# Row standard deviation of an 8192 by 8192 fp32 matrix

A Trainium2 kernel in Tile, and a series of changes to it. Each change is traced through the code, then its result is given.

The sync engine loads 30 groups of two rows per partition into three buffers of 64 KiB per partition, `x0` to `x2`, then four tail rows per partition. For the first 29 groups the vector engine writes row sums to `s_all` and the scalar engine writes sums of squares to `q_all`, 27 groups in a `Fori` loop and two unrolled. For each group of the loop the tensor engine waits on `lane` and gives the scalar loop a `token`; for all 29 groups it raises `free` for the refills once both engines have finished the group. The last group and the tail rows are split by columns between scalar activations and `bn_stats`; the variances of all rows but the tail row loaded last pass through tensor-engine transposes into PSUM, that last row through a vector transpose, before `Sqrt` and the stores. All of this runs in one critical section and is ordered by hand-written semaphore counts.

## The reference

~~~python
import numpy as np
def setup_inputs():
    return {
        "x": np.random.randn(8192, 8192).astype(np.float32),
    }
def reference(x: np.ndarray) -> np.ndarray:
    return np.std(x, axis=1)
import numpy as _np_drawn
_drawn = setup_inputs
def setup_inputs():
    _np_drawn.random.seed(6380020)
    return _drawn()
~~~

## The kernel

This version passes the check below.

~~~python
from contextlib import ExitStack
import concourse.bass as bass
import concourse.tile as tile
from concourse import bass_utils, mybir
from concourse._compat import with_exitstack
FP32 = mybir.dt.float32
ACTF = mybir.ActivationFunctionType
ALU = mybir.AluOpType
@with_exitstack
def kernel_body(
    ctx: ExitStack,
    tc: tile.TileContext,
    x: bass.AP,
    out: bass.AP,
):
    ctx.enter_context(tc.tile_critical(sync_engine=mybir.EngineType.Pool))
    nc = tc.nc
    P = nc.NUM_PARTITIONS
    R, C = x.shape
    N = float(C)
    F = nc.vector.BN_STATS_FMAX
    SD = nc.vector.BN_STATS_DIM
    AX = mybir.AxisListType.X
    TR = 4
    G = (R // P - TR) // 2
    B0 = 2 * (G - 1)
    T0 = 2 * G * P
    xg = x[0:T0, :].rearrange("(g p j) m -> g p (j m)", g=G, p=P, j=2)
    xt_rows = x[T0:R, :].rearrange("(t p) m -> t p m", p=P)
    out_g = out[0:T0].rearrange("(g q) -> g q", q=2 * P)
    out_t = out[T0:R].rearrange("(t p) -> t p", p=P)
    out_l = out[T0:T0 + P].rearrange("(b i) -> b i", b=4)
    ACT_ROW = 3072
    N_D = float(C - ACT_ROW)
    H = C // 2
    pieces = [(3072, 768), (1536, 1024), (1024, 0), (1024, 512), (512, 0), (512, 0), (256, 0), (256, 0)]
    def sb(name, shape, dt=FP32):
        return ctx.enter_context(nc.sbuf_tensor(name, shape, dt))[:]
    def sem(name):
        return ctx.enter_context(nc.semaphore(name))
    NBUF = 3
    buf = [sb(f"x{i}", [P, 2 * C]) for i in range(NBUF)]
    dump = sb("dump", [P, C], mybir.dt.uint8)
    s_all = sb("s_all", [P, 2 * G + TR])
    q_all = sb("q_all", [P, 2 * G + TR])
    half = sb("half", [P, 2])
    agg = sb("agg", [P, 2 * G + TR - 1 - B0, 2])
    ident = sb("ident", [P, P])
    cinv = sb("cinv", [P, 1])
    nd = sb("nd", [P, 1])
    vN = sb("vN", [P, 2 * G])
    m2 = sb("m2", [P, 2 * G])
    u, w, uq, wq = (sb(n, [P, TR]) for n in ("u", "w", "uq", "wq"))
    t3 = sb("t3", [P, TR - 1])
    warm = sb("warm", [P, 1])
    fin = sb("fin", [P, 33])
    tr = sb("tr", [P, 32])
    std_l = sb("std_l", [P, 32])
    std_t = sb("std_t", [TR - 1, P])
    std_g = sb("std_g", [G, P, 2])
    n_act = sum(1 for _, a in pieces if a)
    n_bn = sum(-(-(n - a) // F) for n, a in pieces)
    tri = sb("tri", [P, 3 * n_act + n_bn * SD])
    q_p = sb("q_p", [P, n_act])
    m_p = sb("m_p", [P, n_act])
    bns = [sb(f"bn{i}", [P, (C - ACT_ROW) // F * SD]) for i in range(2)]
    ps_t = ctx.enter_context(nc.psum_tensor("ps_t", [TR - 1, P], FP32))[:]
    ps_g = ctx.enter_context(nc.psum_tensor("ps_g", [G, 2, P], FP32))[:]
    class Line:
        def __init__(self, eng, name):
            self.eng, self.sem, self.n = eng, sem(name), 0
        def did(self, ins):
            ins.then_inc(self.sem, 1)
            self.n += 1
            return self.n
        def need(self, line, n):
            self.eng.wait_ge(line.sem, n)
    V = Line(nc.vector, "v")
    A = Line(nc.scalar, "a")
    Q = Line(nc.gpsimd, "q")
    T = Line(nc.tensor, "t")
    free, token, row_done, squared = sem("free"), sem("token"), sem("row_done"), sem("squared")
    lane = [sem(f"lane{i}") for i in range(NBUF)]
    NT = 4 + len(pieces)
    tail = [sem(f"tail{i}") for i in range(NT)]
    done_g, done_t, done_l = sem("done_g"), sem("done_t"), sem("done_l")
    def landed(g):
        return lane[g % NBUF], 16 * (g // NBUF + 1 + (g % NBUF == 0))
    xl, xa, xb = (buf[k % NBUF] for k in (G - 1, G, G + 1))
    for eng in (nc.vector, nc.scalar):
        eng.addr_align(128, offset=0, max_nops=0)
    def load(dst, src, s):
        nc.sync.dma_start(out=dst, in_=src).then_inc(s, 16)
    load(buf[0][:16], xg[0][:16], lane[0])
    load(buf[0][16:], xg[0][16:], lane[0])
    for g in range(1, G):
        if g >= NBUF:
            nc.sync.wait_ge(free, g - NBUF + 1)
        load(buf[g % NBUF], xg[g], lane[g % NBUF])
    nc.sync.wait_ge(free, G - NBUF + 1)
    for i, t in enumerate((1, 2)):
        load(xa[:, i * C:(i + 1) * C], xt_rows[t], tail[i])
    nc.sync.wait_ge(free, G - NBUF + 2)
    for h in range(2):
        load(xb[:, h * H:(h + 1) * H], xt_rows[3][:, h * H:(h + 1) * H], tail[2 + h])
    c0 = 0
    for i, (n, _) in enumerate(pieces):
        load(xb[:, C + c0:C + c0 + n], xt_rows[0][:, c0:c0 + n], tail[4 + i])
        c0 += n
    def q_op(op, *args, **kw):
        Q.need(Q, Q.n)
        return Q.did(op(*args, **kw))
    q_warm = Q.did(nc.gpsimd.memset(warm, 1.0))
    Q.did(nc.gpsimd.memset(ident, 1.0))
    q_ident = q_op(nc.gpsimd.affine_select, out=ident, in_=ident, compare_op=ALU.is_equal,
                   fill=0.0, base=0, pattern=[[-1, P]], channel_multiplier=1)
    Q.did(nc.gpsimd.memset(cinv, 1.0 / N))
    Q.did(nc.gpsimd.memset(nd, N_D))
    for j, a in enumerate(a for _, a in pieces if a):
        Q.did(nc.gpsimd.memset(tri[:, 3 * j:3 * j + 1], float(a)))
    Q.did(nc.gpsimd.memset(fin, 0.0))
    v_group = []
    for g in range(G - 1):
        nc.vector.wait_ge(*landed(g))
        v_group.append(V.did(nc.vector.reduce_sum(
            out=s_all[:, 2 * g:2 * g + 2],
            in_=buf[g % NBUF].rearrange("p (j m) -> p j m", j=2), axis=AX)))
    def squash(src, n, func, acc, scale=1.0):
        A.need(A, A.n)
        return nc.scalar.activation(out=dump[:, 0:n], in_=src, func=func, scale=scale, accum_out=acc)
    LOOPS = (G - 1) // NBUF
    A.need(Q, q_warm)
    A.did(nc.scalar.activation(out=warm, in_=warm, func=ACTF.Sqrt))
    with nc.scalar.Fori(0, LOOPS * 2 * NBUF, 2 * NBUF) as col:
        for b in range(NBUF):
            nc.scalar.wait_ge(token, 1)
            nc.scalar.nop().then_inc(token, -1)
            for j in range(2):
                squash(buf[b][:, j * C:(j + 1) * C], C, ACTF.Square,
                       q_all[:, bass.ds(col + (2 * b + j), 1)]).then_inc(row_done, 1)
                nc.scalar.wait_ge(row_done, 1)
                nc.scalar.nop().then_inc(row_done, -1)
            nc.scalar.nop().then_inc(squared, 1)
    a_group = {}
    for g in range(LOOPS * NBUF, G - 1):
        nc.scalar.wait_ge(*landed(g))
        for j in range(2):
            a_group[g] = A.did(squash(buf[g % NBUF][:, j * C:(j + 1) * C], C, ACTF.Square,
                                      q_all[:, 2 * g + j:2 * g + j + 1]))
    a_groups = A.n
    for g in range(G - 1):
        if g < LOOPS * NBUF:
            nc.tensor.wait_ge(*landed(g))
            nc.tensor.nop().then_inc(token, 1)
        T.need(V, v_group[g])
        if g in a_group:
            T.need(A, a_group[g])
        else:
            nc.tensor.wait_ge(squared, g + 1)
        nc.tensor.nop().then_inc(free, 1)
    def bn_cols(bn, k, src):
        n = src.shape[1]
        for d0 in range(0, n, F):
            V.did(nc.vector.bn_stats(out=bn[:, k * SD:(k + 1) * SD], in_=src[:, d0:min(n, d0 + F)]))
            k += 1
        return k
    def aggregated(out_ap, bn):
        V.need(V, V.n)
        return V.did(nc.vector.bn_aggr(out=out_ap, in_=bn))
    def shared(r, parts):
        bn = bns[r % 2]
        k = 0
        for i, (src, arrived) in enumerate(parts):
            a = ACT_ROW // len(parts)
            qa, sa = (q_all[:, r:r + 1], s_all[:, r:r + 1]) if i == 0 else (half[:, 1:2], half[:, 0:1])
            nc.scalar.wait_ge(*arrived)
            A.did(squash(src[:, 0:a], a, ACTF.Square, qa))
            A.did(squash(src[:, 0:a], a, ACTF.Copy, sa))
            nc.vector.wait_ge(*arrived)
            k = bn_cols(bn, k, src[:, a:src.shape[1]])
        aggregated(agg[:, r - B0, :], bn)
    def joined(out_ap, r0, r1):
        n = r1 - r0
        ndb = nd.to_broadcast((P, n))
        cb = cinv.to_broadcast((P, n))
        dm, dv = agg[:, r0 - B0:r1 - B0, 0], agg[:, r0 - B0:r1 - B0, 1]
        u_, w_ = uq[:, 0:n], wq[:, 0:n]
        q_op(nc.gpsimd.tensor_mul, u_, dm, dm)
        q_op(nc.gpsimd.tensor_add, u_, u_, dv)
        q_op(nc.gpsimd.tensor_mul, u_, u_, ndb)
        q_op(nc.gpsimd.tensor_add, u_, u_, q_all[:, r0:r1])
        q_op(nc.gpsimd.tensor_mul, w_, dm, ndb)
        q_op(nc.gpsimd.tensor_add, w_, w_, s_all[:, r0:r1])
        q_op(nc.gpsimd.tensor_mul, w_, w_, w_)
        q_op(nc.gpsimd.tensor_mul, w_, w_, cb)
        return q_op(nc.gpsimd.tensor_sub, out_ap, u_, w_)
    def v_op(op, *args, **kw):
        V.need(V, V.n)
        return V.did(op(*args, **kw))
    last = landed(G - 1)
    V.need(A, a_groups)
    v_op(nc.vector.scalar_tensor_tensor, out=m2[:, 0:B0], in0=s_all[:, 0:B0], scalar=1.0 / N,
         in1=s_all[:, 0:B0], op0=ALU.mult, op1=ALU.mult)
    v_op(nc.vector.tensor_sub, vN[:, 0:B0], q_all[:, 0:B0], m2[:, 0:B0])
    shared(B0, [(xl[:, 0:C], last)])
    shared(B0 + 1, [(xl[:, C:2 * C], last)])
    a_pair = A.n
    shared(2 * G, [(xa[:, 0:C], (tail[0], 16))])
    V.need(A, a_pair)
    dm, dv = agg[:, 0:2, 0], agg[:, 0:2, 1]
    u_, w_ = u[:, 0:2], w[:, 0:2]
    v_op(nc.vector.tensor_mul, u_, dm, dm)
    v_op(nc.vector.tensor_add, u_, u_, dv)
    v_op(nc.vector.scalar_tensor_tensor, out=u_, in0=u_, scalar=N_D, in1=q_all[:, B0:2 * G],
         op0=ALU.mult, op1=ALU.add)
    V.did(nc.vector.scalar_tensor_tensor(out=w_, in0=dm, scalar=N_D, in1=s_all[:, B0:2 * G],
                                         op0=ALU.mult, op1=ALU.add))
    v_op(nc.vector.scalar_tensor_tensor, out=w_, in0=w_, scalar=1.0 / N, in1=w_,
         op0=ALU.mult, op1=ALU.mult)
    v_groups = v_op(nc.vector.tensor_sub, vN[:, B0:2 * G], u_, w_)
    vg = vN.rearrange("p (g j) -> p g j", j=2)
    T.need(V, v_groups)
    T.need(Q, q_ident)
    for j in range(2):
        T.did(nc.tensor.transpose(ps_g[:, j, :], vg[:, :, j], ident))
    shared(2 * G + 1, [(xa[:, C:2 * C], (tail[1], 16))])
    A.need(T, T.n)
    for j in range(2):
        a_std = A.did(nc.scalar.activation(out=std_g[:, :, j], in_=ps_g[:, j, :], func=ACTF.Sqrt,
                                           scale=1.0 / N))
    nc.sync.wait_ge(A.sem, a_std)
    nc.sync.dma_start(out=out_g, in_=std_g.rearrange("g p j -> g (p j)")).then_inc(done_g, 16)
    r = 2 * G + 2
    shared(r, [(xb[:, 0:H], (tail[2], 16)), (xb[:, H:C], (tail[3], 16))])
    v_blocks, a_blocks = V.n, A.n
    c0, k, j = C, 0, 0
    for i, (n, a) in enumerate(pieces):
        src = xb[:, c0:c0 + n]
        if a:
            cnt, mean, m2v = (tri[:, 3 * j + e:3 * j + e + 1] for e in range(3))
            nc.scalar.wait_ge(tail[4 + i], 16)
            A.did(squash(src[:, 0:a], a, ACTF.Copy, mean, scale=1.0 / a))
            A.did(squash(src[:, 0:a], a, ACTF.Square, q_p[:, j:j + 1]))
            if j == 0:
                Q.need(V, v_blocks)
                Q.need(A, a_blocks)
                q_op(nc.gpsimd.tensor_add, s_all[:, r:r + 1], s_all[:, r:r + 1], half[:, 0:1])
                q_op(nc.gpsimd.tensor_add, q_all[:, r:r + 1], q_all[:, r:r + 1], half[:, 1:2])
                T.need(Q, joined(t3, 2 * G, r + 1))
                T.did(nc.tensor.transpose(ps_t, t3, ident))
            Q.need(A, A.n)
            q_op(nc.gpsimd.tensor_mul, m_p[:, j:j + 1], mean, mean)
            q_op(nc.gpsimd.tensor_mul, m_p[:, j:j + 1], m_p[:, j:j + 1], cnt)
            q_op(nc.gpsimd.tensor_sub, m2v, q_p[:, j:j + 1], m_p[:, j:j + 1])
            j += 1
        nc.vector.wait_ge(tail[4 + i], 16)
        k = bn_cols(tri[:, 3 * n_act:], k, src[:, a:n])
        c0 += n
    A.need(T, T.n)
    a_std = A.did(nc.scalar.activation(out=std_t, in_=ps_t, func=ACTF.Sqrt, scale=1.0 / N))
    nc.sync.wait_ge(A.sem, a_std)
    nc.sync.dma_start(out=out_t[1:TR], in_=std_t).then_inc(done_t, 16)
    V.need(Q, Q.n)
    aggregated(fin[:, 0:2], tri)
    V.need(V, V.n)
    v_fin = V.did(nc.vector.transpose(out=tr, in_=fin[:, 1:33]))
    A.need(V, v_fin)
    A.did(nc.scalar.activation(out=std_l, in_=tr, func=ACTF.Sqrt))
    nc.sync.wait_ge(A.sem, A.n)
    nc.sync.dma_start(out=out_l, in_=std_l[0:P:32, :]).then_inc(done_l, 16)
    nc.sync.wait_ge(done_g, 16)
    nc.sync.wait_ge(done_t, 16)
    nc.sync.wait_ge(done_l, 16)
_INS = ['x']
_OUTS = [((8192,), 'float32')]
def kernel(**inputs):
    import numpy as _np
    import concourse.bacc as _bacc
    import concourse.tile as _tile
    from concourse import mybir as _mybir
    from concourse.bass_utils import run_bass_kernel_spmd as _run
    nc = _bacc.Bacc("TRN2", target_bir_lowering=False, num_devices=1)
    arrays, args = {}, []
    for name in _INS:
        a = _np.ascontiguousarray(inputs[name])
        if a.dtype.kind in "iu":
            a = a.astype(_np.int64)
        arrays[f"in_{name}_dram"] = a
        args.append(nc.dram_tensor(f"in_{name}_dram", a.shape, _mybir.dt.from_np(a.dtype), kind="ExternalInput").ap())
    for i, (shape, dtype) in enumerate(_OUTS):
        dt = _mybir.dt.from_np(_np.dtype(dtype))
        args.append(nc.dram_tensor(f"out_{i}_dram", shape, dt, kind="ExternalOutput").ap())
    with _tile.TileContext(nc) as tc:
        kernel_body(tc, *args)
    r = _run(nc, [arrays], core_ids=[0])
    got = tuple(r.results[0][f"out_{i}_dram"] for i in range(len(_OUTS)))
    return got[0]
~~~

## The check

Each version is built for the chip and then run in the instruction-level simulator with its race detector on. The run must end, and the outputs must be finite and agree with the reference within bounds. A version can fail by a data race (a PSUM bank conflict among them), a semaphore race, a deadlock, NaN or inf, wrong values, a read of memory that it has not written, or a refusal by the build. The simulator fills memory that was never written with NaN and refuses most reads of bytes that still belong to an earlier tile. Tile gives a tile its slot at its first write; tiles of one tag take their slots in the order in which the code first writes them, while other ready work may be reordered; a deadlock over slots is found when the kernel is built.

## Change 1, to the kernel above

~~~diff
--- before.py
+++ after.py
@@ -22,14 +22,17 @@
     SD = nc.vector.BN_STATS_DIM
     AX = mybir.AxisListType.X
     TR = 4
+    E = 16
     G = (R // P - TR) // 2
+    GA = (R // P - E) // 2
     B0 = 2 * (G - 1)
-    T0 = 2 * G * P
-    xg = x[0:T0, :].rearrange("(g p j) m -> g p (j m)", g=G, p=P, j=2)
-    xt_rows = x[T0:R, :].rearrange("(t p) m -> t p m", p=P)
+    T0 = 2 * GA * P
+    xg = x[0:T0, :].rearrange("(g p j) m -> g p (j m)", g=GA, p=P, j=2)
+    xe = x[T0:R, :].rearrange("(p e) m -> p (e m)", p=P)
+    xg = [xg[g] for g in range(GA)] + [xe[:, 2 * k * C:2 * (k + 1) * C] for k in range(G - GA)]
+    xt_rows = [xe[:, (E - TR + t) * C:(E - TR + t + 1) * C] for t in range(TR)]
     out_g = out[0:T0].rearrange("(g q) -> g q", q=2 * P)
-    out_t = out[T0:R].rearrange("(t p) -> t p", p=P)
-    out_l = out[T0:T0 + P].rearrange("(b i) -> b i", b=4)
+    out_e = out[T0:R].rearrange("(p e) -> p e", p=P)
     ACT_ROW = 3072
     N_D = float(C - ACT_ROW)
     H = C // 2
@@ -53,19 +56,16 @@
     u, w, uq, wq = (sb(n, [P, TR]) for n in ("u", "w", "uq", "wq"))
     t3 = sb("t3", [P, TR - 1])
     warm = sb("warm", [P, 1])
-    fin = sb("fin", [P, 33])
-    tr = sb("tr", [P, 32])
-    std_l = sb("std_l", [P, 32])
-    std_t = sb("std_t", [TR - 1, P])
-    std_g = sb("std_g", [G, P, 2])
+    fin = sb("fin", [P, 2])
+    std_e = sb("std_e", [P, E])
+    std_g = sb("std_g", [GA, P, 2])
     n_act = sum(1 for _, a in pieces if a)
     n_bn = sum(-(-(n - a) // F) for n, a in pieces)
     tri = sb("tri", [P, 3 * n_act + n_bn * SD])
     q_p = sb("q_p", [P, n_act])
     m_p = sb("m_p", [P, n_act])
     bns = [sb(f"bn{i}", [P, (C - ACT_ROW) // F * SD]) for i in range(2)]
-    ps_t = ctx.enter_context(nc.psum_tensor("ps_t", [TR - 1, P], FP32))[:]
-    ps_g = ctx.enter_context(nc.psum_tensor("ps_g", [G, 2, P], FP32))[:]
+    ps_g = ctx.enter_context(nc.psum_tensor("ps_g", [GA, 2, P], FP32))[:]
     class Line:
         def __init__(self, eng, name):
             self.eng, self.sem, self.n = eng, sem(name), 0
@@ -83,29 +83,27 @@
     lane = [sem(f"lane{i}") for i in range(NBUF)]
     NT = 4 + len(pieces)
     tail = [sem(f"tail{i}") for i in range(NT)]
-    done_g, done_t, done_l = sem("done_g"), sem("done_t"), sem("done_l")
+    done_g, done_e = sem("done_g"), sem("done_e")
     def landed(g):
-        return lane[g % NBUF], 16 * (g // NBUF + 1 + (g % NBUF == 0))
+        return lane[g % NBUF], 16 * (g // NBUF + 1)
     xl, xa, xb = (buf[k % NBUF] for k in (G - 1, G, G + 1))
     for eng in (nc.vector, nc.scalar):
         eng.addr_align(128, offset=0, max_nops=0)
     def load(dst, src, s):
         nc.sync.dma_start(out=dst, in_=src).then_inc(s, 16)
-    load(buf[0][:16], xg[0][:16], lane[0])
-    load(buf[0][16:], xg[0][16:], lane[0])
-    for g in range(1, G):
+    for g in range(G):
         if g >= NBUF:
             nc.sync.wait_ge(free, g - NBUF + 1)
         load(buf[g % NBUF], xg[g], lane[g % NBUF])
     nc.sync.wait_ge(free, G - NBUF + 1)
-    for i, t in enumerate((1, 2)):
+    for i, t in enumerate((0, 1)):
         load(xa[:, i * C:(i + 1) * C], xt_rows[t], tail[i])
     nc.sync.wait_ge(free, G - NBUF + 2)
     for h in range(2):
-        load(xb[:, h * H:(h + 1) * H], xt_rows[3][:, h * H:(h + 1) * H], tail[2 + h])
+        load(xb[:, h * H:(h + 1) * H], xt_rows[2][:, h * H:(h + 1) * H], tail[2 + h])
     c0 = 0
     for i, (n, _) in enumerate(pieces):
-        load(xb[:, C + c0:C + c0 + n], xt_rows[0][:, c0:c0 + n], tail[4 + i])
+        load(xb[:, C + c0:C + c0 + n], xt_rows[3][:, c0:c0 + n], tail[4 + i])
         c0 += n
     def q_op(op, *args, **kw):
         Q.need(Q, Q.n)
@@ -118,7 +116,6 @@
     Q.did(nc.gpsimd.memset(nd, N_D))
     for j, a in enumerate(a for _, a in pieces if a):
         Q.did(nc.gpsimd.memset(tri[:, 3 * j:3 * j + 1], float(a)))
-    Q.did(nc.gpsimd.memset(fin, 0.0))
     v_group = []
     for g in range(G - 1):
         nc.vector.wait_ge(*landed(g))
@@ -218,7 +215,7 @@
     v_op(nc.vector.scalar_tensor_tensor, out=w_, in0=w_, scalar=1.0 / N, in1=w_,
          op0=ALU.mult, op1=ALU.mult)
     v_groups = v_op(nc.vector.tensor_sub, vN[:, B0:2 * G], u_, w_)
-    vg = vN.rearrange("p (g j) -> p g j", j=2)
+    vg = vN[:, 0:2 * GA].rearrange("p (g j) -> p g j", j=2)
     T.need(V, v_groups)
     T.need(Q, q_ident)
     for j in range(2):
@@ -228,6 +225,8 @@
     for j in range(2):
         a_std = A.did(nc.scalar.activation(out=std_g[:, :, j], in_=ps_g[:, j, :], func=ACTF.Sqrt,
                                            scale=1.0 / N))
+    A.did(nc.scalar.activation(out=std_e[:, 0:E - TR], in_=vN[:, 2 * GA:2 * G], func=ACTF.Sqrt,
+                               scale=1.0 / N))
     nc.sync.wait_ge(A.sem, a_std)
     nc.sync.dma_start(out=out_g, in_=std_g.rearrange("g p j -> g (p j)")).then_inc(done_g, 16)
     r = 2 * G + 2
@@ -246,8 +245,7 @@
                 Q.need(A, a_blocks)
                 q_op(nc.gpsimd.tensor_add, s_all[:, r:r + 1], s_all[:, r:r + 1], half[:, 0:1])
                 q_op(nc.gpsimd.tensor_add, q_all[:, r:r + 1], q_all[:, r:r + 1], half[:, 1:2])
-                T.need(Q, joined(t3, 2 * G, r + 1))
-                T.did(nc.tensor.transpose(ps_t, t3, ident))
+                q_t3 = joined(t3, 2 * G, r + 1)
             Q.need(A, A.n)
             q_op(nc.gpsimd.tensor_mul, m_p[:, j:j + 1], mean, mean)
             q_op(nc.gpsimd.tensor_mul, m_p[:, j:j + 1], m_p[:, j:j + 1], cnt)
@@ -256,21 +254,16 @@
         nc.vector.wait_ge(tail[4 + i], 16)
         k = bn_cols(tri[:, 3 * n_act:], k, src[:, a:n])
         c0 += n
-    A.need(T, T.n)
-    a_std = A.did(nc.scalar.activation(out=std_t, in_=ps_t, func=ACTF.Sqrt, scale=1.0 / N))
-    nc.sync.wait_ge(A.sem, a_std)
-    nc.sync.dma_start(out=out_t[1:TR], in_=std_t).then_inc(done_t, 16)
+    A.need(Q, q_t3)
+    A.did(nc.scalar.activation(out=std_e[:, E - TR:E - 1], in_=t3, func=ACTF.Sqrt, scale=1.0 / N))
     V.need(Q, Q.n)
-    aggregated(fin[:, 0:2], tri)
-    V.need(V, V.n)
-    v_fin = V.did(nc.vector.transpose(out=tr, in_=fin[:, 1:33]))
+    v_fin = aggregated(fin, tri)
     A.need(V, v_fin)
-    A.did(nc.scalar.activation(out=std_l, in_=tr, func=ACTF.Sqrt))
+    A.did(nc.scalar.activation(out=std_e[:, E - 1:E], in_=fin[:, 1:2], func=ACTF.Sqrt))
     nc.sync.wait_ge(A.sem, A.n)
-    nc.sync.dma_start(out=out_l, in_=std_l[0:P:32, :]).then_inc(done_l, 16)
+    nc.sync.dma_start(out=out_e, in_=std_e).then_inc(done_e, 16)
     nc.sync.wait_ge(done_g, 16)
-    nc.sync.wait_ge(done_t, 16)
-    nc.sync.wait_ge(done_l, 16)
+    nc.sync.wait_ge(done_e, 16)
 _INS = ['x']
 _OUTS = [((8192,), 'float32')]
 def kernel(**inputs):
~~~

The last 16 rows per partition are now read partition-major, their results gathered in `std_e` and stored by one DMA, and the first group is loaded by one DMA. Two things are to be checked: whether each column of `std_e` holds the row that `out_e` stores from it, and whether the waits before each access to `vN`, `t3`, `fin` and `std_e` cover the producers.

`G` is 30, `GA` is 24 and `T0` is 6144. `xe` puts row 6144 + 16p + e in partition p, block e. Groups 24 to 29 are the pairs e = 0 to 11, so `vN[:, 48:60]` holds those rows in order and feeds `std_e[:, 0:12]`. `xt_rows[t]` is e = 12 + t: t = 0, 1, 2 go through `t3` to columns 12 to 14, and t = 3 through `fin` to column 15. `out_e` uses the same p, e order. The first 48 columns of `vN` make the 24 partitions of `ps_g`.

The transposes wait for `v_groups`, and `A.need(T, T.n)` precedes the scalar read of `vN`. `A.need(Q, q_t3)` covers the final subtraction into `t3`. `bn_aggr` writes both columns of `fin`, and `A.need(V, v_fin)` precedes its read. The store waits for `A.n`, a total with one increment per counted scalar instruction, so all three writers of `std_e` have finished.

Each load adds 16 to its lane, and `landed` asks 16 * (g // 3 + 1).

Verdict: it passes the check.

Result: the version passed the check.

## Change 2, to the kernel above

~~~diff
--- before.py
+++ after.py
@@ -13,8 +13,9 @@
     x: bass.AP,
     out: bass.AP,
 ):
-    ctx.enter_context(tc.tile_critical(sync_engine=mybir.EngineType.Pool))
-    nc = tc.nc
+    ctx.enter_context(tc.tile_critical())
+    std_kernel(ctx, tc.nc, x, out)
+def std_kernel(ctx, nc, x, out):
     P = nc.NUM_PARTITIONS
     R, C = x.shape
     N = float(C)
@@ -33,7 +34,7 @@
     ACT_ROW = 3072
     N_D = float(C - ACT_ROW)
     H = C // 2
-    pieces = [(3072, 768), (1536, 1024), (1024, 0), (1024, 512), (512, 0), (512, 0), (256, 0), (256, 0)]
+    pieces = [(3072, 768), (1536, 1024), (1024, 0), (1024, 512), (512, 0), (512, 0), (512, 0)]
     def sb(name, shape, dt=FP32):
         return ctx.enter_context(nc.sbuf_tensor(name, shape, dt))[:]
     def sem(name):
@@ -50,7 +51,8 @@
     nd = sb("nd", [P, 1])
     vN = sb("vN", [P, 2 * G])
     m2 = sb("m2", [P, 2 * G])
-    u, w, uq, wq = (sb(n, [P, TR]) for n in ("u", "w", "uq", "wq"))
+    u = sb("u", [P, TR])
+    w = sb("w", [P, TR])
     t3 = sb("t3", [P, TR - 1])
     warm = sb("warm", [P, 1])
     fin = sb("fin", [P, 33])
@@ -85,34 +87,32 @@
     tail = [sem(f"tail{i}") for i in range(NT)]
     done_g, done_t, done_l = sem("done_g"), sem("done_t"), sem("done_l")
     def landed(g):
-        return lane[g % NBUF], 16 * (g // NBUF + 1 + (g % NBUF == 0))
+        return lane[g % NBUF], 16 * (g // NBUF + 1)
     xl, xa, xb = (buf[k % NBUF] for k in (G - 1, G, G + 1))
     for eng in (nc.vector, nc.scalar):
         eng.addr_align(128, offset=0, max_nops=0)
-    def load(dst, src, s):
-        nc.sync.dma_start(out=dst, in_=src).then_inc(s, 16)
-    load(buf[0][:16], xg[0][:16], lane[0])
-    load(buf[0][16:], xg[0][16:], lane[0])
-    for g in range(1, G):
+    for g in range(G):
         if g >= NBUF:
             nc.sync.wait_ge(free, g - NBUF + 1)
-        load(buf[g % NBUF], xg[g], lane[g % NBUF])
+        nc.sync.dma_start(out=buf[g % NBUF], in_=xg[g]).then_inc(lane[g % NBUF], 16)
     nc.sync.wait_ge(free, G - NBUF + 1)
     for i, t in enumerate((1, 2)):
-        load(xa[:, i * C:(i + 1) * C], xt_rows[t], tail[i])
+        nc.sync.dma_start(out=xa[:, i * C:(i + 1) * C], in_=xt_rows[t]).then_inc(tail[i], 16)
     nc.sync.wait_ge(free, G - NBUF + 2)
     for h in range(2):
-        load(xb[:, h * H:(h + 1) * H], xt_rows[3][:, h * H:(h + 1) * H], tail[2 + h])
+        nc.sync.dma_start(out=xb[:, h * H:(h + 1) * H],
+                          in_=xt_rows[3][:, h * H:(h + 1) * H]).then_inc(tail[2 + h], 16)
     c0 = 0
     for i, (n, _) in enumerate(pieces):
-        load(xb[:, C + c0:C + c0 + n], xt_rows[0][:, c0:c0 + n], tail[4 + i])
+        nc.sync.dma_start(out=xb[:, C + c0:C + c0 + n],
+                          in_=xt_rows[0][:, c0:c0 + n]).then_inc(tail[4 + i], 16)
         c0 += n
     def q_op(op, *args, **kw):
         Q.need(Q, Q.n)
         return Q.did(op(*args, **kw))
     q_warm = Q.did(nc.gpsimd.memset(warm, 1.0))
     Q.did(nc.gpsimd.memset(ident, 1.0))
-    q_ident = q_op(nc.gpsimd.affine_select, out=ident, in_=ident, compare_op=ALU.is_equal,
+    q_op(nc.gpsimd.affine_select, out=ident, in_=ident, compare_op=ALU.is_equal,
                    fill=0.0, base=0, pattern=[[-1, P]], channel_multiplier=1)
     Q.did(nc.gpsimd.memset(cinv, 1.0 / N))
     Q.did(nc.gpsimd.memset(nd, N_D))
@@ -184,7 +184,7 @@
         ndb = nd.to_broadcast((P, n))
         cb = cinv.to_broadcast((P, n))
         dm, dv = agg[:, r0 - B0:r1 - B0, 0], agg[:, r0 - B0:r1 - B0, 1]
-        u_, w_ = uq[:, 0:n], wq[:, 0:n]
+        u_, w_ = u[:, 0:n], w[:, 0:n]
         q_op(nc.gpsimd.tensor_mul, u_, dm, dm)
         q_op(nc.gpsimd.tensor_add, u_, u_, dv)
         q_op(nc.gpsimd.tensor_mul, u_, u_, ndb)
@@ -194,33 +194,21 @@
         q_op(nc.gpsimd.tensor_mul, w_, w_, w_)
         q_op(nc.gpsimd.tensor_mul, w_, w_, cb)
         return q_op(nc.gpsimd.tensor_sub, out_ap, u_, w_)
-    def v_op(op, *args, **kw):
-        V.need(V, V.n)
-        return V.did(op(*args, **kw))
     last = landed(G - 1)
-    V.need(A, a_groups)
-    v_op(nc.vector.scalar_tensor_tensor, out=m2[:, 0:B0], in0=s_all[:, 0:B0], scalar=1.0 / N,
-         in1=s_all[:, 0:B0], op0=ALU.mult, op1=ALU.mult)
-    v_op(nc.vector.tensor_sub, vN[:, 0:B0], q_all[:, 0:B0], m2[:, 0:B0])
     shared(B0, [(xl[:, 0:C], last)])
     shared(B0 + 1, [(xl[:, C:2 * C], last)])
-    a_pair = A.n
+    v_pair, a_pair = V.n, A.n
     shared(2 * G, [(xa[:, 0:C], (tail[0], 16))])
-    V.need(A, a_pair)
-    dm, dv = agg[:, 0:2, 0], agg[:, 0:2, 1]
-    u_, w_ = u[:, 0:2], w[:, 0:2]
-    v_op(nc.vector.tensor_mul, u_, dm, dm)
-    v_op(nc.vector.tensor_add, u_, u_, dv)
-    v_op(nc.vector.scalar_tensor_tensor, out=u_, in0=u_, scalar=N_D, in1=q_all[:, B0:2 * G],
-         op0=ALU.mult, op1=ALU.add)
-    V.did(nc.vector.scalar_tensor_tensor(out=w_, in0=dm, scalar=N_D, in1=s_all[:, B0:2 * G],
-                                         op0=ALU.mult, op1=ALU.add))
-    v_op(nc.vector.scalar_tensor_tensor, out=w_, in0=w_, scalar=1.0 / N, in1=w_,
-         op0=ALU.mult, op1=ALU.mult)
-    v_groups = v_op(nc.vector.tensor_sub, vN[:, B0:2 * G], u_, w_)
+    Q.need(V, v_group[-1])
+    Q.need(A, a_groups)
+    q_op(nc.gpsimd.tensor_mul, m2[:, 0:B0], s_all[:, 0:B0], s_all[:, 0:B0])
+    q_op(nc.gpsimd.tensor_mul, m2[:, 0:B0], m2[:, 0:B0], cinv.to_broadcast((P, B0)))
+    q_op(nc.gpsimd.tensor_sub, vN[:, 0:B0], q_all[:, 0:B0], m2[:, 0:B0])
+    Q.need(V, v_pair)
+    Q.need(A, a_pair)
+    q_groups = joined(vN[:, B0:2 * G], B0, 2 * G)
     vg = vN.rearrange("p (g j) -> p g j", j=2)
-    T.need(V, v_groups)
-    T.need(Q, q_ident)
+    T.need(Q, q_groups)
     for j in range(2):
         T.did(nc.tensor.transpose(ps_g[:, j, :], vg[:, :, j], ident))
     shared(2 * G + 1, [(xa[:, C:2 * C], (tail[1], 16))])
@@ -266,8 +254,8 @@
     v_fin = V.did(nc.vector.transpose(out=tr, in_=fin[:, 1:33]))
     A.need(V, v_fin)
     A.did(nc.scalar.activation(out=std_l, in_=tr, func=ACTF.Sqrt))
-    nc.sync.wait_ge(A.sem, A.n)
-    nc.sync.dma_start(out=out_l, in_=std_l[0:P:32, :]).then_inc(done_l, 16)
+    A.need(A, A.n)
+    nc.scalar.dma_start(out=out_l, in_=std_l[0:P:32, :]).then_inc(done_l, 16)
     nc.sync.wait_ge(done_g, 16)
     nc.sync.wait_ge(done_t, 16)
     nc.sync.wait_ge(done_l, 16)
~~~

The body moves to `std_kernel` under a default `tile_critical()`, the group variances move to GpSimd, `u` and `w` serve both `joined` calls, the first group's load is unsplit, and `out_l` is stored from the scalar queue. Two things are to be checked: whether `landed` matches the increments on `lane`, and whether the waits on `Q` cover every input and reuse in `joined`.

`for g in range(G)` issues one DMA per group, each adding 16 to `lane[g % NBUF]`. Group g is load number g // 3 + 1 on its lane, and `landed` asks 16 * (g // 3 + 1), for instance 160 at g = 27. A refill waits until `free` shows its buffer's previous group consumed, so no later load's increments fill an earlier count.

`q_op` waits for all `Q.n` earlier GpSimd instructions before each step, so no write to `u` or `w` passes a pending read, inside one `joined` call or between the two. `v_group[-1]` and `a_groups` cover columns 0 to 57 of `s_all` and `q_all`; the loop's 54 columns of `q_all` were each awaited on `row_done` before the counted squares. `v_pair` and `a_pair` cover `agg[:, 0:2, :]` and columns 58 and 59; `v_blocks` and `a_blocks` cover the call for `t3`. `T.need(Q, q_groups)` is a total that includes `ident`.

`A.need(A, A.n)` precedes the scalar-queue store, `done_l` is awaited, and the seven `pieces` sum to 8192.

Verdict: it passes the check.

Result: the version passed the check.

## Change 3, to the kernel above

~~~diff
--- before.py
+++ after.py
@@ -13,7 +13,6 @@
     x: bass.AP,
     out: bass.AP,
 ):
-    ctx.enter_context(tc.tile_critical(sync_engine=mybir.EngineType.Pool))
     nc = tc.nc
     P = nc.NUM_PARTITIONS
     R, C = x.shape
@@ -37,8 +36,17 @@
     def sb(name, shape, dt=FP32):
         return ctx.enter_context(nc.sbuf_tensor(name, shape, dt))[:]
     def sem(name):
-        return ctx.enter_context(nc.semaphore(name))
+        return tc.alloc_semaphore(name)
     NBUF = 3
+    def load(dst, src, s):
+        return nc.sync.dma_start(out=dst, in_=src).then_inc(s, 16)
+    lane = [sem(f"lane{i}") for i in range(NBUF)]
+    with ExitStack() as early:
+        buf0 = [early.enter_context(nc.sbuf_tensor(f"first{i}", [P, 2 * C], FP32))[:] for i in range(NBUF)]
+        first = [load(buf0[0][:16], xg[0][:16], lane[0]), load(buf0[0][16:], xg[0][16:], lane[0])]
+        first += [load(buf0[g], xg[g], lane[g]) for g in range(1, NBUF)]
+        for ins in first:
+            tc.no_tile_sem_insts.add(ins.ins.name)
     buf = [sb(f"x{i}", [P, 2 * C]) for i in range(NBUF)]
     dump = sb("dump", [P, C], mybir.dt.uint8)
     s_all = sb("s_all", [P, 2 * G + TR])
@@ -80,22 +88,18 @@
     Q = Line(nc.gpsimd, "q")
     T = Line(nc.tensor, "t")
     free, token, row_done, squared = sem("free"), sem("token"), sem("row_done"), sem("squared")
-    lane = [sem(f"lane{i}") for i in range(NBUF)]
     NT = 4 + len(pieces)
     tail = [sem(f"tail{i}") for i in range(NT)]
     done_g, done_t, done_l = sem("done_g"), sem("done_t"), sem("done_l")
     def landed(g):
         return lane[g % NBUF], 16 * (g // NBUF + 1 + (g % NBUF == 0))
     xl, xa, xb = (buf[k % NBUF] for k in (G - 1, G, G + 1))
+    tc.no_sync_barrier()
+    ctx.enter_context(tc.tile_critical(sync_engine=mybir.EngineType.Pool))
     for eng in (nc.vector, nc.scalar):
         eng.addr_align(128, offset=0, max_nops=0)
-    def load(dst, src, s):
-        nc.sync.dma_start(out=dst, in_=src).then_inc(s, 16)
-    load(buf[0][:16], xg[0][:16], lane[0])
-    load(buf[0][16:], xg[0][16:], lane[0])
-    for g in range(1, G):
-        if g >= NBUF:
-            nc.sync.wait_ge(free, g - NBUF + 1)
+    for g in range(NBUF, G):
+        nc.sync.wait_ge(free, g - NBUF + 1)
         load(buf[g % NBUF], xg[g], lane[g % NBUF])
     nc.sync.wait_ge(free, G - NBUF + 1)
     for i, t in enumerate((1, 2)):
~~~

The first three groups' loads move ahead of the critical section into short-lived `first{i}` buffers, semaphores come from `tc.alloc_semaphore`, and `tc.no_sync_barrier()` precedes `tile_critical`. Two things are to be checked: whether that barrier keeps the early loads ahead of the section's waits on `lane`, and whether each `x{i}` occupies exactly the bytes that `first{i}` was loaded into.

`tc.no_sync_barrier()` stands between the four early loads and the section and is there to keep what is traced before it in front; arrival of the data is left to `lane`. Two loads bring `lane[0]` to 32, and one each brings `lane[1]` and `lane[2]` to 16. `landed(0)` asks 32, `landed(1)` and `landed(2)` ask 16, so these waits are met.

`first{i}` and `x{i}` are each three `[P, 2 * C]` fp32 tensors, 64 KiB per partition apiece. Six would need 384 KiB of a 224 KiB partition, so `x{i}`, allocated in the same order once `early` has closed, reuse the released bytes.

Those bytes were written as `first0`. The first write under the name `x0` is the refill with group 3, which waits for `free` at 1, and so for the reading of group 0. The `reduce_sum` and `Square` of group 0 therefore read `x0` while its bytes still belong to `first0`, and the simulator refuses the read. On a chip the bytes would hold the right rows; only the simulator's ownership rule is broken.

Verdict: it reads memory that it has not written, or goes out of bounds.

Result: the version read memory that it had not written, or went out of bounds.

~~~text
RuntimeError: Attempt to read data for sbuf tensor x0 (id: 9) accessed memory that's potentially conflicting with
  - first0 (line 45, id: 6)
~~~

## Change 4, on top of change 2

~~~diff
--- before.py
+++ after.py
@@ -112,13 +112,12 @@
         return Q.did(op(*args, **kw))
     q_warm = Q.did(nc.gpsimd.memset(warm, 1.0))
     Q.did(nc.gpsimd.memset(ident, 1.0))
-    q_op(nc.gpsimd.affine_select, out=ident, in_=ident, compare_op=ALU.is_equal,
+    q_ident = q_op(nc.gpsimd.affine_select, out=ident, in_=ident, compare_op=ALU.is_equal,
                    fill=0.0, base=0, pattern=[[-1, P]], channel_multiplier=1)
     Q.did(nc.gpsimd.memset(cinv, 1.0 / N))
     Q.did(nc.gpsimd.memset(nd, N_D))
     for j, a in enumerate(a for _, a in pieces if a):
         Q.did(nc.gpsimd.memset(tri[:, 3 * j:3 * j + 1], float(a)))
-    Q.did(nc.gpsimd.memset(fin, 0.0))
     v_group = []
     for g in range(G - 1):
         nc.vector.wait_ge(*landed(g))
~~~

The memset of `fin` to zero is removed, and the result of the `affine_select` is kept in `q_ident`. Two things are to be checked: whether every element of `fin[:, 1:33]` that `nc.vector.transpose` reads has been written, and whether the counts on `Q` that later waits use still cover `ident` and the remaining memsets.

`fin` is declared `[P, 33]`. With the memset gone its only writer is `aggregated(fin[:, 0:2], tri)`, which fills columns 0 and 1. The next vector instruction, `nc.vector.transpose(out=tr, in_=fin[:, 1:33])`, reads 32 columns, 1 to 32. Column 1 is written and 31 columns are not, so the simulator refuses this read of memory that was never written.

A chip would store the right answer. The Trainium skill's page "VectorE: DVE Perf Modes" gives the transpose as independent 32 by 32 blocks, so `fin[:, 1]` lands in rows 0, 32, 64 and 96 of `tr`, and `std_l[0:P:32, :]` stores only those. The stray columns go to rows that are not stored, so only the simulator's rule is broken.

At the second place, `Q.did` runs once less and every later wait uses a count taken as the code is traced. `T.need(Q, q_groups)` is a total of all earlier GpSimd instructions, so it covers `ident`, and `V.need(Q, Q.n)` covers the three memsets of `tri`. `q_ident` is bound and no wait uses it.

Verdict: it reads memory that it has not written, or goes out of bounds.

Result: the version read memory that it had not written, or went out of bounds.

~~~text
RuntimeError: Attempt to read data for sbuf tensor fin (id: 23) accessed memory that's partially uninitialized
~~~

## Change 5, to the kernel above

~~~diff
--- before.py
+++ after.py
@@ -91,9 +91,7 @@
         eng.addr_align(128, offset=0, max_nops=0)
     def load(dst, src, s):
         nc.sync.dma_start(out=dst, in_=src).then_inc(s, 16)
-    load(buf[0][:16], xg[0][:16], lane[0])
-    load(buf[0][16:], xg[0][16:], lane[0])
-    for g in range(1, G):
+    for g in range(G):
         if g >= NBUF:
             nc.sync.wait_ge(free, g - NBUF + 1)
         load(buf[g % NBUF], xg[g], lane[g % NBUF])
~~~

The first group is loaded by one DMA inside the common loop, where two DMAs had loaded it, and `landed` is left as it was. Two things are to be checked: whether `lane[0]` reaches each count that `landed` returns from the loads of that group and earlier ones, and whether the waits on `free` before refills of `buf[0]` can be met.

The loop `for g in range(G)` issues one DMA for group 0, which adds 16 to `lane[0]`. `landed(0)` returns 16 * (0 + 1 + 1) = 32. For every group 3k the count asked is 16 * (k + 2), while the loads up to and including that group give 16 * (k + 1), one load short each time. Lanes 1 and 2 agree with their waits.

The missing 16 could come only from group 3. On the sync queue that load stands behind `nc.sync.wait_ge(free, g - NBUF + 1)`, which needs `free` at 1. `free` is raised by the tensor engine at the end of its pass for g = 0, and that pass begins with `nc.tensor.wait_ge(*landed(g))`, the 32 that `lane[0]` has not reached. Sync waits for tensor and tensor waits for sync.

The other engines hang on the same count. The first `reduce_sum` waits for `lane[0]` at 32, the scalar loop waits for a `token` that stands behind the tensor engine's wait, and GpSimd comes to wait for vector counts that never arrive. Nothing can move.

Verdict: it deadlocks.

Result: the version deadlocked.

~~~text
DeadlockException: Deadlock detected!
simulate(): machine quiescent with 17 timeline(s) still parked — deadlock:
  core 0 I-141: parked on SemWait { wait: SyncWait { sync_type: semaphore, id: 108, ant_name: Some("lane0"), wait_mode: sem_ge_imm, wait_value: Some(32), wait_reg: None }, receive_overhead_ns: 7 }
  core 0 I-143: parked on DeviceAcquire { device: Engine { engine: DVE, component: WAIT_STAGE }, role: OTHER, parts: DeviceParts { mask: 65535, mode: 0 } }
  core 0 I-145: parked on DeviceAcquire { device: Engine { engine: DVE, component: WAIT_STAGE }, role: OTHER, parts: DeviceParts { mask: 65535, mode: 0 } }
  core 0 I-147: parked on DeviceAcquire { device: Engine { engine: DVE, component: WAIT_STAGE }, role: OTHER, parts: DeviceParts { mask: 65535, mode: 0 } }
[cut]
~~~

## Change 6, on top of change 1

~~~diff
--- before.py
+++ after.py
@@ -110,12 +110,13 @@
         return Q.did(op(*args, **kw))
     q_warm = Q.did(nc.gpsimd.memset(warm, 1.0))
     Q.did(nc.gpsimd.memset(ident, 1.0))
-    q_ident = q_op(nc.gpsimd.affine_select, out=ident, in_=ident, compare_op=ALU.is_equal,
+    q_op(nc.gpsimd.affine_select, out=ident, in_=ident, compare_op=ALU.is_equal,
                    fill=0.0, base=0, pattern=[[-1, P]], channel_multiplier=1)
     Q.did(nc.gpsimd.memset(cinv, 1.0 / N))
     Q.did(nc.gpsimd.memset(nd, N_D))
     for j, a in enumerate(a for _, a in pieces if a):
         Q.did(nc.gpsimd.memset(tri[:, 3 * j:3 * j + 1], float(a)))
+    Q.did(nc.gpsimd.memset(fin, 0.0))
     v_group = []
     for g in range(G - 1):
         nc.vector.wait_ge(*landed(g))
@@ -191,33 +192,21 @@
         q_op(nc.gpsimd.tensor_mul, w_, w_, w_)
         q_op(nc.gpsimd.tensor_mul, w_, w_, cb)
         return q_op(nc.gpsimd.tensor_sub, out_ap, u_, w_)
-    def v_op(op, *args, **kw):
-        V.need(V, V.n)
-        return V.did(op(*args, **kw))
     last = landed(G - 1)
-    V.need(A, a_groups)
-    v_op(nc.vector.scalar_tensor_tensor, out=m2[:, 0:B0], in0=s_all[:, 0:B0], scalar=1.0 / N,
-         in1=s_all[:, 0:B0], op0=ALU.mult, op1=ALU.mult)
-    v_op(nc.vector.tensor_sub, vN[:, 0:B0], q_all[:, 0:B0], m2[:, 0:B0])
     shared(B0, [(xl[:, 0:C], last)])
     shared(B0 + 1, [(xl[:, C:2 * C], last)])
-    a_pair = A.n
+    v_pair, a_pair = V.n, A.n
     shared(2 * G, [(xa[:, 0:C], (tail[0], 16))])
-    V.need(A, a_pair)
-    dm, dv = agg[:, 0:2, 0], agg[:, 0:2, 1]
-    u_, w_ = u[:, 0:2], w[:, 0:2]
-    v_op(nc.vector.tensor_mul, u_, dm, dm)
-    v_op(nc.vector.tensor_add, u_, u_, dv)
-    v_op(nc.vector.scalar_tensor_tensor, out=u_, in0=u_, scalar=N_D, in1=q_all[:, B0:2 * G],
-         op0=ALU.mult, op1=ALU.add)
-    V.did(nc.vector.scalar_tensor_tensor(out=w_, in0=dm, scalar=N_D, in1=s_all[:, B0:2 * G],
-                                         op0=ALU.mult, op1=ALU.add))
-    v_op(nc.vector.scalar_tensor_tensor, out=w_, in0=w_, scalar=1.0 / N, in1=w_,
-         op0=ALU.mult, op1=ALU.mult)
-    v_groups = v_op(nc.vector.tensor_sub, vN[:, B0:2 * G], u_, w_)
-    vg = vN[:, 0:2 * GA].rearrange("p (g j) -> p g j", j=2)
-    T.need(V, v_groups)
-    T.need(Q, q_ident)
+    Q.need(V, v_group[-1])
+    Q.need(A, a_groups)
+    q_op(nc.gpsimd.tensor_mul, m2[:, 0:B0], s_all[:, 0:B0], s_all[:, 0:B0])
+    q_op(nc.gpsimd.tensor_mul, m2[:, 0:B0], m2[:, 0:B0], cinv.to_broadcast((P, B0)))
+    q_op(nc.gpsimd.tensor_sub, vN[:, 0:B0], q_all[:, 0:B0], m2[:, 0:B0])
+    Q.need(V, v_pair)
+    Q.need(A, a_pair)
+    q_groups = joined(vN[:, B0:2 * G], B0, 2 * G)
+    vg = vN.rearrange("p (g j) -> p g j", j=2)
+    T.need(Q, q_groups)
     for j in range(2):
         T.did(nc.tensor.transpose(ps_g[:, j, :], vg[:, :, j], ident))
     shared(2 * G + 1, [(xa[:, C:2 * C], (tail[1], 16))])
@@ -225,8 +214,6 @@
     for j in range(2):
         a_std = A.did(nc.scalar.activation(out=std_g[:, :, j], in_=ps_g[:, j, :], func=ACTF.Sqrt,
                                            scale=1.0 / N))
-    A.did(nc.scalar.activation(out=std_e[:, 0:E - TR], in_=vN[:, 2 * GA:2 * G], func=ACTF.Sqrt,
-                               scale=1.0 / N))
     nc.sync.wait_ge(A.sem, a_std)
     nc.sync.dma_start(out=out_g, in_=std_g.rearrange("g p j -> g (p j)")).then_inc(done_g, 16)
     r = 2 * G + 2
~~~

The group variances move from the vector engine to GpSimd, those of the last group through `joined`, `vg` spans all of `vN`, `fin` is cleared first, and the activation into `std_e[:, 0:E - TR]` is dropped. Two things are to be checked: whether the groups in `vg` match the partitions of `ps_g`, and whether every column of `std_e` is written before the store to `out_e`.

`vN` keeps 2 * G = 60 columns, and `vg = vN.rearrange("p (g j) -> p g j", j=2)` takes all of them, 30 groups. `ps_g` is still `[GA, 2, P]` with `GA` = 24. The transpose of `vg[:, :, j]`, 128 partitions by 30 columns, has 30 output partitions, and `ps_g[:, j, :]` offers 24. The operand shapes disagree, so the build refuses the first transpose.

At the second place, columns 12 to 14 of `std_e` come from `t3` and column 15 from `fin`. The activation that wrote `std_e[:, 0:E - TR]` is gone, so twelve columns have no writer, while the store to `out_e` reads all sixteen. That is a second fault, a read of unwritten memory at run time; the shapes are compared earlier, while the kernel is being built.

The move to GpSimd itself is ordered. `Q.need(V, v_group[-1])` and `Q.need(A, a_groups)` precede the use of columns 0 to 57, `v_pair` and `a_pair` precede `joined`, and the total `q_groups` covers `ident`. The refusal comes from the group count alone.

Verdict: the build refuses it.

Result: the version was refused by the build.

~~~text
AssertionError: matmul output partition dimension mismatch: expected 30 (lhsT free dimension), but got 24
  line 274, in kernel: kernel_body(tc, *args)
  line 211, in kernel_body: T.did(nc.tensor.transpose(ps_g[:, j, :], vg[:, :, j], ident))
~~~
